# A change to a kernel

A Trainium2 kernel in Tile. Each change is traced through the code before it is run; then its result is given, and at the end why.

## The inputs

From the reference program:

~~~python
D_MODEL = 1024
BATCH = 1
SEQ = 256
DEPTH = 2
D_FF = 2816
HEAD_DIM = 64
N_Q_HEADS = 16
N_KV_HEADS = 2
Q_PER_KV = N_Q_HEADS // N_KV_HEADS
ATTN_WIDTH = N_Q_HEADS * HEAD_DIM
KV_WIDTH = N_KV_HEADS * HEAD_DIM
WINDOW = 128
ATTN_BLOCK = 128
SGU_CHUNK = 128
SGU_GROUPS = 8
SGU_GROUP_CH = 128
SGU_WIDTH = SGU_GROUPS * SGU_GROUP_CH
IN_SPLIT_SIZES = (ATTN_WIDTH, KV_WIDTH, KV_WIDTH, SGU_WIDTH, SGU_WIDTH, D_MODEL, D_MODEL)
IN_WIDTH = sum(IN_SPLIT_SIZES)
IN_SPLIT_POINTS = tuple(int(p) for p in np.cumsum(IN_SPLIT_SIZES)[:-1])
RMS_EPS = 1e-6
LN_EPS = 1e-5
MASK_VALUE = -1e30
kernel_name = "hybrid_swa_sink_gmlp_macaron_sandwich"
_drawn_inputs = setup_inputs
def setup_inputs(seed: int = 0) -> dict:
    key = jax.random.key(seed)
    ks = iter(jax.random.split(key, 32))
    f32 = jnp.float32
    def nrm(shape, fan_in, scale=1.0):
        return jax.random.normal(next(ks), shape, f32) * (scale * fan_in ** -0.5)
    def gain(shape):
        return 1.0 + 0.05 * jax.random.normal(next(ks), shape, f32)
    L, D = DEPTH, D_MODEL
    return {
        "x": jax.random.normal(next(ks), (BATCH, SEQ, D), f32),
        "ffn1_pre_g": gain((L, D)),
        "ffn1_w1": nrm((L, D, 2 * D_FF), D),
        "ffn1_w2": nrm((L, D_FF, D), D_FF),
        "ffn1_post_g": gain((L, D)),
        "mix_pre_g": gain((L, D)),
        "w_in": nrm((L, D, IN_WIDTH), D),
        "attn_sinks": 0.5 * jax.random.normal(next(ks), (L, N_Q_HEADS), f32),
        "sgu_ln_g": gain((L, SGU_WIDTH)),
        "sgu_ln_b": 0.02 * jax.random.normal(next(ks), (L, SGU_WIDTH), f32),
        "sgu_w": nrm((L, SGU_GROUPS, SGU_CHUNK, SGU_CHUNK), SGU_CHUNK, 0.5),
        "sgu_b": gain((L, SGU_GROUPS, SGU_CHUNK)),
        "w_attn_branch": nrm((L, ATTN_WIDTH, D), ATTN_WIDTH),
        "w_sgu_branch": nrm((L, SGU_WIDTH, D), SGU_WIDTH),
        "w_out": nrm((L, D, D), D),
        "mix_post_g": gain((L, D)),
        "ffn2_pre_g": gain((L, D)),
        "ffn2_w1": nrm((L, D, 2 * D_FF), D),
        "ffn2_w2": nrm((L, D_FF, D), D_FF),
        "ffn2_post_g": gain((L, D)),
    }
def setup_inputs(seed=0):
    import zlib
    import numpy as np
    out = dict(_drawn_inputs(seed))
    spreads = {}
    factors = {'attn_sinks': 4.665, 'sgu_ln_g': 3.855, 'sgu_ln_b': 8.0}
    for name, (base, spread) in spreads.items():
        noise = np.random.default_rng([zlib.crc32(name.encode()), seed]).standard_normal(out[name].shape)
        drawn = base * np.exp(spread * noise) if base else spread * noise
        out[name] = __import__('jax').numpy.asarray(drawn.astype(out[name].dtype))
    for name, factor in factors.items():
        out[name] = (out[name] * factor).astype(out[name].dtype)
    return out
~~~

## The kernel

This version passes the check below. Parts that the changes do not touch are left out, as marked.

~~~python
from contextlib import ExitStack
import concourse.bass as bass
import concourse.tile as tile
from concourse import mybir
from concourse._compat import with_exitstack
from concourse.masks import make_identity
F32 = mybir.dt.float32
F32R = mybir.dt.float32r
I32 = mybir.dt.int32
AF = mybir.ActivationFunctionType
ALU = mybir.AluOpType
PSUM = bass.MemoryType.PSUM
P = 128
D = 1024
KD = D // P
S = 256
NT = S // P
F = 2816
FC = F // P
FA = 4
DEPTH = 2
NH = 16
NKV = 2
HD = 64
G = 8
RMS_EPS = 1e-6
LN_EPS = 1e-5
MASK = -1e30
RING = 9
RAW = 4
STAG = 4
AHEAD = 7
HOLD = 4
LEAD = (9, 7, 5, 2)
LEAD_MIX = (6, 5, 4, 2)
AMONG = {1: "m8", 3: "n8"}
TURN = 1
TURN1 = 1
CUT = 128
WARM = (11, 8)
ATTEND = (14, 17, 20, 24, 27, 29)
GATING = (8, 10, 8, 11)
@with_exitstack
def trunk(ctx: ExitStack, tc: tile.TileContext, a: dict, out: bass.AP):
    nc = tc.nc
    def pool(name, bufs, **kw):
        return ctx.enter_context(tc.tile_pool(name=name, bufs=bufs, **kw))
    const = pool("const", 1)
    rawp = pool("raw", RAW)
    ring = pool("ring", RING)
    xtp = pool("xt", 1)
    m8 = pool("m8", 6)
    n8 = pool("n8", 2)
    t4 = pool("t4", 2)
    t2 = pool("t2", 6)
    kvp = pool("kv", 1)
    gp = pool("gp", 2)
# ... lines 58 to 63 left out
    def new(p, shape, tag, dt=F32, **kw):
        ids[0] += 1
        return p.tile(shape, dt, tag=tag, name=f"{tag}_{ids[0]}", **kw)
    def f(ap):
        return ap.bitcast(F32)
    def flat(ap):
        return ap.rearrange("p a b -> p (a b)")
    class Stream:
        def __init__(self):
            self.src, self.where = [], []
            self.raw, self.split = {}, {}
            self.loaded = self.ready = 0
            self.free = RING
        def add(self, src, where="ring"):
            self.src.append(src)
            self.where.append(where)
            return len(self.src) - 1
        def load(self, n):
            while self.loaded < min(n, len(self.src)):
                u = self.loaded
                self.raw[u] = new(rawp, [P, 1024], "raw")
                nc.sync.dma_start(self.raw[u], self.src[u])
                self.loaded += 1
        def upto(self, n, spare=0):
            while self.ready < min(n, len(self.src)):
                u = self.ready
                if self.where[u] == "ring":
                    if self.free <= spare:
                        return
                    self.free -= 1
                self.load(u + 1)
                if self.where[u] == "ring":
                    h, lo = new(ring, [P, 1024], "wh", F32R), new(ring, [P, 1024], "wl", F32R)
                else:
                    at = self.where[u]
                    both = new({"m8": m8, "n8": n8}[at], [P, 2, 1024], at, F32R)
                    h, lo = both[:, 0, :], both[:, 1, :]
                raw = self.raw.pop(u)
                nc.scalar.copy(h, raw)
                nc.vector.tensor_tensor(out=lo, in0=raw, in1=f(h), op=ALU.subtract)
                self.split[u] = (h, lo)
                self.ready += 1
                self.load(u + 1 + RAW)
        def __getitem__(self, u):
            self.upto(u + 1)
            return self.split[u]
        def done(self, u):
            self.free += self.where[u] == "ring"
    st = Stream()
    def split(h, lo, src):
        nc.scalar.copy(h, src)
        nc.vector.tensor_tensor(out=lo, in0=src, in1=f(h), op=ALU.subtract)
    def halves():
        return [slice(h * 512, (h + 1) * 512) for h in range(2)]
    def square(parts, h, src):
        junk = new(t2, [P, 512], "t2")
        nc.scalar.activation(junk, src, AF.Square, accum_out=parts[:, h:h + 1])
    def rsqrt(sums):
        ys, ws = [], []
        for v, k in sums:
            y = new(tiny, [P, 1], "ry")
            nc.vector.tensor_scalar(out=y.bitcast(I32), in0=v.bitcast(I32), scalar1=-0.5,
                                    scalar2=float(0x5F3759DF + (k << 23)), op0=ALU.mult, op1=ALU.add)
            ys.append(y)
        for v, k in sums:
            w = new(tiny, [P, 1], "rw")
            nc.vector.tensor_scalar(out=w, in0=v, scalar1=-0.5 / 4.0 ** k, scalar2=None, op0=ALU.mult)
            ws.append(w)
        for _ in range(3):
            ts = []
            for y, w in zip(ys, ws):
                t = new(tiny, [P, 1], "rt")
                nc.vector.scalar_tensor_tensor(out=t, in0=y, scalar=w, in1=y, op0=ALU.mult, op1=ALU.mult)
                ts.append(t)
            for i, t in enumerate(ts):
                y = new(tiny, [P, 1], "ry")
                nc.vector.scalar_tensor_tensor(out=y, in0=t, scalar=1.5, in1=ys[i], op0=ALU.add, op1=ALU.mult)
                ys[i] = y
        return ys
    def total(parts):
        v = new(tiny, [P, 1], "rv")
        nc.vector.scalar_tensor_tensor(out=v, in0=parts[:, 0:1], scalar=D * RMS_EPS, in1=parts[:, 1:2],
                                       op0=ALU.add, op1=ALU.add)
        return v
    def bank():
        return new(mm, [P, 512], "mm")
    def transpose4(src, c0):
        ps = bank().rearrange("p (a b) -> p a b", a=4)
        for k in range(4):
            nc.tensor.transpose(ps[:, k, :], src[:, (c0 + k) * P:(c0 + k + 1) * P], ident)
        return ps
    def rows_of(t):
        return slice(t * P, (t + 1) * P)
    def gain(name, l):
        g = new(gp, [P, D], "gain")
        nc.sync.dma_start(g, a[name][l:l + 1, :].partition_broadcast(P))
        return g
    def diagonal(rs):
        n = len(rs)
        dg = new(t2, [P, n, P], "t2")
        for i, r in enumerate(rs):
            nc.vector.tensor_scalar(out=dg[:, i, :], in0=ident, scalar1=r, scalar2=None, op0=ALU.mult)
        return dg
    def spread(dg):
        n = dg.shape[1]
        ps = bank()[:, 0:n * P]
        nc.tensor.matmul(ps, ones, flat(dg), start=True, stop=True)
        rb = new(t2, [P, n, P], "t2")
        nc.scalar.copy(flat(rb), ps)
        return rb
    def bc4(ap):
        return ap.unsqueeze(1).to_broadcast([P, 4, P])
    def passes(o, sh, sl, wh, wl, which, start, stop):
        every = ((sh, wh), (sh, wl), (sl, wh))
        for i in which:
            nc.tensor.matmul(o, every[i][0], every[i][1], start=start and i == 0, stop=stop and i == 2)
    def feature_major(o, u, ah, al):
        wh, wl = st[u]
        for k in range(KD):
            ks = slice(k * P, (k + 1) * P)
            nc.tensor.matmul(o, wh[:, ks], ah[:, k, :], start=(k == 0), stop=False)
            nc.tensor.matmul(o, wh[:, ks], al[:, k, :], start=False, stop=False)
            nc.tensor.matmul(o, wl[:, ks], ah[:, k, :], start=False, stop=(k == KD - 1))
        st.done(u)
    def feature_pair(o, u, both):
        wh, wl = st[u]
        wide = [(o, wh, flat(both[:, k]), k) for k in range(KD)]
        narrow = [(o[:, 0:S], wl, both[:, k, 0, :], k) for k in range(KD)]
        todo = wide[:-1] + narrow + wide[-1:]
        for i, (out_, w, x, k) in enumerate(todo):
            nc.tensor.matmul(out_, w[:, k * P:(k + 1) * P], x, start=(i == 0), stop=(i == len(todo) - 1))
        st.done(u)
    class FirstFFN:
        def __init__(self, l, i, early=()):
            self.units = list(early)
            for u in range(len(early), 8):
                self.units.append(st.add(a[f"ffn{i}_w1"][l, u], "m8" if u < HOLD else "ring"))
            self.o = [None, None]
        def begin(self, t):
            self.o[t] = [bank(), bank()]
        def steps(self, t, xth, xtl):
            def one(half, k, which=(0, 1, 2)):
                h, lo = st[self.units[half * 4 + k // 2]]
                ws = slice(k % 2 * 512, (k % 2 + 1) * 512)
                passes(self.o[t][half], xth[:, k, rows_of(t)], xtl[:, k, rows_of(t)], h[:, ws], lo[:, ws],
                       which, k == 0, k == KD - 1)
                if t == 1 and k % 2 and 2 in which:
                    st.done(self.units[half * 4 + k // 2])
            hi = [lambda k=k: one(0, k, (0, 1)) for k in range(4)]
            lo = [lambda k=k: one(0, k, (2,)) for k in range(4)]
            rest = [lambda h=h, k=k: one(h, k, (0, 1, 2)) for h in range(2) for k in range(4 * (1 - h), KD)]
            return hi, lo, rest, one
# ... lines 216 to 226 left out
            def turn():
                split(hts[0][0][:, 0:FA, rows_of(t)], hts[0][1][:, 0:FA, rows_of(t)], transpose4(hh, 0))
            return turn
    class FirstMix:
        def __init__(self, l):
            self.units = [st.add(a["w_in"][l, u], "m8" if u < HOLD else "ring") for u in range(10)]
            self.o = [None, None]
            self.kv = [None, None]
        def begin(self, t):
            self.o[t] = [bank(), bank()]
        def steps(self, t, xth, xtl):
            def one(k, which):
                h, lo = st[self.units[k]]
                for i in which:
                    for o, b in zip(self.o[t], halves()):
                        passes(o, xth[:, k, rows_of(t)], xtl[:, k, rows_of(t)], h[:, b], lo[:, b],
                               (i,), k == 0, k == KD - 1)
                if t == 1 and 2 in which:
                    st.done(self.units[k])
            def two(k):
                if k == 0:
                    self.kv[t] = bank()
                h, lo = st[self.units[8 + k // 4]]
                ws = slice(k % 4 * 256, (k % 4 + 1) * 256)
                passes(self.kv[t][:, 0:256], xth[:, k, rows_of(t)], xtl[:, k, rows_of(t)], h[:, ws], lo[:, ws],
                       (0, 1, 2), k == 0, k == KD - 1)
                if t == 1 and k % 4 == 3:
                    st.done(self.units[8 + k // 4])
            hi = [lambda k=k: one(k, (0, 1)) for k in range(4)]
            lo = [lambda k=k: one(k, (2,)) for k in range(4)]
            rest = [lambda k=k: one(k, (0, 1, 2)) for k in range(4, KD)] + [lambda k=k: two(k) for k in range(KD)]
            return hi, lo, rest
        late = 6
        def finish(self, t, r, kv):
            vs, vv, kth, ktl, lng, lnb = kv
            sc = 1.0 if r is None else r
            o2 = self.kv[t]
            kd = new(t2, [P, NKV, 2, HD], "t2")
            ksrc = o2[:, P:2 * P].rearrange("p (g d) -> p g d", g=NKV)
            for i in range(2):
                nc.vector.tensor_scalar(out=kd[:, :, i, :], in0=ksrc, scalar1=sc, scalar2=None, op0=ALU.mult)
            for o, b in zip(self.o[t], halves()):
                nc.scalar.activation(vs[:, t, b], o, AF.Gelu, scale=sc)
            vsrc = o2[:, 0:P].rearrange("p (g d) -> p g d", g=NKV)
            nc.scalar.activation(vv[:, t, :, 0, :], vsrc, AF.Copy, scale=sc)
            nc.vector.scalar_tensor_tensor(out=vv[:, t, :, 1, :], in0=vsrc, scalar=sc,
                                           in1=f(vv[:, t, :, 0, :]), op0=ALU.mult, op1=ALU.subtract)
            def turn():
                kp = bank()[:, 0:NKV * P].rearrange("p (a b) -> p a b", a=NKV)
                for g in range(NKV):
                    nc.tensor.transpose(kp[:, g, :], kd[:, g, :, :].rearrange("p r d -> p (r d)"), ident)
                nc.scalar.copy(kth[:, :, rows_of(t)], kp)
                for r in range(2):
                    b = slice(r * HD, (r + 1) * HD)
                    nc.vector.tensor_tensor(out=ktl[r][b, :, rows_of(t)], in0=kp[b], in1=f(kth[b, :, rows_of(t)]),
                                            op=ALU.subtract)
                sums = new(tiny2, [P, 2, 6], "st")
                for h in range(2):
                    nc.vector.bn_stats(sums[:, h, :], vs[:, t, h * 512:(h + 1) * 512])
                mv = new(tiny2, [P, 2], "mv")
                nc.vector.bn_aggr(mv, sums.rearrange("p a b -> p (a b)"))
                ve = new(tiny, [P, 1], "rv")
                nc.vector.tensor_scalar(out=ve, in0=mv[:, 1:2], scalar1=LN_EPS, scalar2=None, op0=ALU.add)
                rs, = rsqrt([(ve, 0)])
                nc.vector.tensor_scalar(out=vs[:, t, :], in0=vs[:, t, :], scalar1=mv[:, 0:1], scalar2=rs,
                                        op0=ALU.subtract, op1=ALU.mult)
                nc.gpsimd.tensor_tensor(out=vs[:, t, :], in0=vs[:, t, :], in1=lng, op=ALU.mult)
                nc.gpsimd.tensor_tensor(out=vs[:, t, :], in0=vs[:, t, :], in1=lnb, op=ALU.add)
            return turn
    def project(units, lhs, k_post, gpost, gpre, nxt, xt):
        n = len(units)
        n0 = n - STAG
        o = [[bank(), bank()] for _ in range(NT)]
        def one(t, c, h, b):
            lh, ll = lhs(c)
            wh, wl = st[units[c]]
            passes(o[t][h], lh[:, rows_of(t)], ll[:, rows_of(t)], wh[:, b], wl[:, b], (0, 1, 2), c == 0, c == n - 1)
        end = units[-1] + 1
        fence = end if nxt is None else nxt.first.units[-1] + 1
        lead = LEAD if n > KD else LEAD_MIX
        for c in range(n0):
            for t in range(NT):
                for h, b in enumerate(halves()):
                    one(t, c, h, b)
            st.done(units[c])
            left = n0 - 1 - c
            st.upto(min(end + lead[left], fence) if left < len(lead) else min(units[c] + AHEAD + 1, end))
        parts = [new(tiny2, [P, 2], "parts") for _ in range(NT)]
        og = [new(t4, [P, D], "t4") for _ in range(NT)]
        def measure(t, h):
            square(parts[t], h, o[t][h])
        def weigh_o(t, h):
            b = halves()[h]
            nc.vector.tensor_tensor(out=og[t][:, b], in0=o[t][h], in1=gpost[:, b], op=ALU.mult)
        def add(t, h, r):
            b = halves()[h]
            nc.vector.scalar_tensor_tensor(out=xs[t][:, b], in0=og[t][:, b], scalar=r, in1=xs[t][:, b],
                                           op0=ALU.mult, op1=ALU.add)
        def weigh_x(t, h):
            b = halves()[h]
            nc.vector.tensor_tensor(out=og[t][:, b], in0=xs[t][:, b], in1=gpre[:, b], op=ALU.mult)
        def scale(t, r):
            for b in halves():
                nc.vector.tensor_scalar(out=og[t][:, b], in0=og[t][:, b], scalar1=r, scalar2=None, op0=ALU.mult)
        def head(t, between=None):
            for h in range(2):
                for c in range(n0, n):
                    if h == 1 and c == n - TURN and between:
                        between()
                    one(t, c, h, halves()[h])
                    if t == h == 1:
                        st.done(units[c])
                measure(t, h)
                if h == 0:
                    weigh_o(t, 0)
        if nxt is None:
            root = new(tiny, [P, 1], "rb")
            nc.scalar.activation(root, ones[:, 0:1], AF.Sqrt)
            head(0)
            c = new(t2, [P, 512], "t2")
            nc.scalar.copy(c, o[0][1])
            nc.gpsimd.tensor_tensor(out=og[0][:, 512:D], in0=c, in1=gpost[:, 512:D], op=ALU.mult)
# ... lines 349 to 384 left out
        xth, xtl = xt
        first = nxt.first
        def turn(t, h):
            return transpose4(og[t], h * 4)
        def quarter(t, h):
            return og[t].rearrange("p (a b) -> p a b", a=KD)[:, h * 4:h * 4 + 4, :]
        def high(t, h, ps):
            nc.scalar.copy(xth[:, h * 4:h * 4 + 4, rows_of(t)], ps)
        def low(t, h, ps):
            at = (slice(None), slice(h * 4, h * 4 + 4), rows_of(t))
            nc.vector.tensor_tensor(out=xtl[at], in0=ps, in1=f(xth[at]), op=ALU.subtract)
# ... lines 396 to 403 left out
        def turn00():
            ps[0] = turn(0, 0)
            high(0, 0, ps[0])
# ... lines 407 to 409 left out
        hi, lo, rest = first.steps(0, xth, xtl)[:3]
# ... lines 411 to 446 left out
        hi, lo, rest = first.steps(1, xth, xtl)[:3]
# ... lines 448 to 460 left out
    class FFN:
        def __init__(self, l, i, early=()):
            self.l, self.i = l, i
            w1, w2 = a[f"ffn{i}_w1"][l], a[f"ffn{i}_w2"][l]
            self.first = FirstFFN(l, i, early)
            n = 2 * (FC - FA)
            self.cols = [st.add(w1[8 + u]) for u in range(n)]
            self.rows = [st.add(w2[u]) for u in range(FC)]
            self.into = None
            self.pre, self.post, self.k_post = f"ffn{i}_pre_g", f"ffn{i}_post_g", 4
        def prepare(self):
            self.into = [(new(m8, [P, 8, S], "m8", F32R), new(m8, [P, 8, S], "m8", F32R))]
        def lhs(self, c):
            return self.into[c // 8][0][:, c % 8, :], self.into[c // 8][1][:, c % 8, :]
        def middle(self, xt, xth, xtl, turn1, early):
            for _ in range(2):
                self.into.append((new(m8, [P, 8, S], "m8", F32R), new(m8, [P, 8, S], "m8", F32R)))
            for c in range(FA, FC):
                o = [bank(), bank()]
                us = self.cols[(c - FA) * 2:(c - FA) * 2 + 2]
                for half in range(2):
                    feature_pair(o[half], us[half], xt)
                if c == FA + 2:
                    turn1()
                s = new(t2, [P, 512], "t2")
                y = s.rearrange("p (a b) -> p a b", a=2)
                for half in range(2):
                    nc.scalar.copy(y[:, half, :], o[half][:, S:2 * S])
                    nc.vector.tensor_tensor(out=y[:, half, :], in0=o[half][:, 0:S], in1=y[:, half, :], op=ALU.add)
                    if half == 0:
                        nc.scalar.activation(y[:, 0, :], y[:, 0, :], AF.Silu)
                nc.vector.tensor_tensor(out=y[:, 1, :], in0=y[:, 0, :], in1=y[:, 1, :], op=ALU.mult)
                st.upto(us[1] + 1 + AHEAD)
                hh, hl = self.lhs(c)
                split(hh, hl, s[:, S:2 * S])
                if c == FA + 2:
                    early()
    class Mix:
        def __init__(self, l):
# ... lines 500 to 503 left out
            self.q = [st.add(w[10 + j]) for j in range(KD)]
            self.gb = [st.add(w[34 + j]) for j in range(KD)]
            self.sg = [st.add(a["w_sgu_branch"][l, j]) for j in range(KD)]
            self.ga = [st.add(w[26 + j]) for j in range(KD)]
            self.at = [st.add(a["w_attn_branch"][l, j]) for j in range(KD)]
            self.rows, self.among = [], []
            for j in range(KD):
                self.rows.append(st.add(a["w_out"][l, j]))
                if j in AMONG:
                    self.among.append(st.add(a["ffn2_w1"][l, len(self.among)], AMONG[j]))
            self.into = None
            self.pre, self.post, self.k_post = "mix_pre_g", "mix_post_g", 5
        def tables(self):
            l = self.l
            self.wt = new(lay, [P, G, P], "wt")
            nc.sync.dma_start(self.wt, a["sgu_w"][:, l])
            nc.gpsimd.affine_select(out=self.wt, in_=self.wt, compare_op=ALU.is_ge, fill=0.0, base=0,
                                    pattern=[[0, G], [1, P]], channel_multiplier=-1)
            self.sb = new(lay, [P, G, P], "sb")
            nc.sync.dma_start(self.sb, a["sgu_b"][l:l + 1].partition_broadcast(P))
        def prepare(self):
            vs = new(n8, [P, NT, D], "n8")
            vv = new(kvp, [P, NT, NKV, 2, HD], "vv", F32R)
            kth = new(kvp, [P, NKV, S], "kth", F32R)
            self.into = (vs, vv, kth, ktl, gain("sgu_ln_g", self.l), gain("sgu_ln_b", self.l))
        def lhs(self, c):
            return self.mh[:, c, :], self.ml[:, c, :]
        def gating(self, g):
            vs = self.into[0]
            ps = bank().rearrange("p (a b c) -> p a b c", a=2, b=NT)
            for i in range(2):
                for n in range(NT):
                    nc.tensor.matmul(ps[:, i, n, :], vs[:, n, (g + i) * P:(g + i + 1) * P], self.wt[:, g + i, :],
                                     start=True, stop=True)
            y = new(t2, [P, 2, NT, P], "t2")
            nc.vector.tensor_tensor(out=y, in0=ps, in1=self.sb[:, g:g + 2, :].unsqueeze(2).to_broadcast([P, 2, NT, P]),
                                    op=ALU.add)
            yf = y.rearrange("p a n t -> p a (n t)")
            nc.vector.tensor_tensor(out=yf, in0=yf, in1=self.ut[:, g:g + 2, :], op=ALU.mult)
            split(self.ysh[:, g:g + 2, :], self.ysl[:, g:g + 2, :], yf)
        def attend(self, g, n, heads):
            _, vv, kth, ktl = self.into[:4]
            l, qs_, yah, yal = self.l, self.qs, self.yah, self.yal
            nh = len(heads)
            order = heads[0::2] + heads[1::2]
            nk = (n + 1) * P
            qs = rows_of(n)
            half = nh // 2
            s = [bank().rearrange("p (a b) -> p a b", a=half) for _ in range(2)]
            for i in range(half):
                for r in range(2):
                    q_ = qs_[r][:, heads[0] // 2 + i, qs]
                    nc.tensor.matmul(s[r][:, i, :], q_, kth[:, g, 0:nk], start=True, stop=False)
                    nc.tensor.matmul(s[r][:, i, :], q_, ktl[r][:, g, 0:nk], start=False, stop=True)
            yield 2
            m = new(tiny2, [P, 8], "m")
            p = new(t4, [P, nh, nk], "t4")
            mk = mask.rearrange("p a b -> p (a b)")[:, 256 - nk:]
            for i, hd in enumerate(order):
                nc.vector.tensor_tensor_reduce(out=p[:, i, :], in0=s[i // half][:, i % half, :], in1=mk, scale=1.0,
                                               scalar=sinks[:, l, hd:hd + 1], op0=ALU.add, op1=ALU.max,
                                               accum_out=m[:, i:i + 1])
            nm = new(tiny2, [P, 8], "nm")
            nc.vector.tensor_scalar(out=nm[:, :nh], in0=m[:, :nh], scalar1=-1.0, scalar2=None, op0=ALU.mult)
            sk = new(tiny2, [P, 8], "sk")
            nc.vector.tensor_tensor(
                out=sk[:, :nh].rearrange("p (r j) -> p r j", r=2),
                in0=sinks[:, l, heads[0]:heads[0] + nh].rearrange("p (j r) -> p r j", r=2),
                in1=nm[:, :nh].rearrange("p (r j) -> p r j", r=2), op=ALU.add)
            sm = new(tiny2, [P, 8], "sm")
            for i in range(nh):
                nc.scalar.activation(p[:, i, :], p[:, i, :], AF.Exp, bias=nm[:, i:i + 1],
                                     accum_out=sm[:, i:i + 1])
            nc.scalar.activation(sk[:, :nh], sk[:, :nh], AF.Exp)
            yield 2
            dn = new(tiny2, [P, 8], "dn")
            nc.vector.tensor_tensor(out=dn[:, :nh], in0=sm[:, :nh], in1=sk[:, :nh], op=ALU.add)
            rd = new(tiny2, [P, 8], "rd")
            nc.vector.reciprocal(rd[:, :nh], dn[:, :nh])
            nc.gpsimd.tensor_tensor(out=p, in0=p, in1=rd[:, :nh].unsqueeze(2).to_broadcast([P, nh, nk]),
                                    op=ALU.mult)
            yield 3
            parts = []
            for i0 in range(0, half, 2):
                four = (i0, i0 + 1, half + i0, half + i0 + 1)
                for c in range(n + 1):
                    ps = bank()
                    for i, hd in enumerate(four):
                        nc.tensor.transpose(ps[:, i * P:(i + 1) * P], p[:, hd, c * P:(c + 1) * P], ident)
                    ph, pl = new(t2, [P, 512], "t2", F32R), new(t2, [P, 512], "t2", F32R)
                    split(ph, pl, ps)
                    parts.append((i0, c, ph, pl))
            yield 2
            outs = []
            for i0, c, ph, pl in parts:
                if c == 0:
                    o = bank()
                    outs.append((i0, o))
                v = vv[:, c, g].rearrange("p r d -> p (r d)")
                nc.tensor.matmul(o, v, ph, start=(c == 0), stop=False)
                nc.tensor.matmul(o, v, pl, start=False, stop=(c == n))
            yield 1
            for i0, o in outs:
                o = o.rearrange("p (a b) -> p a b", a=4)
                y0, y = new(t2, [P, 2, P], "t2"), new(t2, [P, 2, P], "t2")
                parity = [(slice(r * HD, (r + 1) * HD), slice((1 - r) * HD, (2 - r) * HD), slice(2 * r, 2 * r + 2))
                          for r in range(2)]
                for own, other, rs in parity:
                    nc.scalar.copy(y0[own], o[other, rs, :])
                for own, other, rs in parity:
                    nc.vector.tensor_tensor(out=y[own], in0=o[own, rs, :], in1=y0[own], op=ALU.add)
                js = slice(heads[0] // 2 + i0, heads[0] // 2 + i0 + 2)
                split(yah[:, js, qs], yal[:, js, qs], y)
        def middle(self, xt, xth, xtl, turn1, early):
            todo = {}
            now = [0]
            def at(slot, fn):
                todo.setdefault(slot, []).append(fn)
            def pairs(units, ah, al, evac):
                for j in range(KD):
                    for fn in todo.pop((now[0], 0), ()):
                        fn()
                    if j % 2 == 0:
                        o = bank().rearrange("p (a b) -> p a b", a=2)
                    feature_major(o[:, j % 2, :], units[j], ah, al)
                    for fn in todo.pop((now[0], 1), ()):
                        fn()
                    if units is self.at:
                        st.upto(self.rows[-1] + 1, 1)
                    else:
                        st.upto(units[j] + 1 + AHEAD)
                    if j % 2:
                        at((now[0] + 1, 1), lambda j=j, o=o: evac(j - 1, o))
                    now[0] += 1
            def drain():
                for k in sorted(todo):
                    for fn in todo.pop(k):
                        fn()
            self.ut = new(n8, [P, G, S], "n8")
            at((4, 0), turn1)
            at((5, 1), early)
            self.ysh, self.ysl = new(m8, [P, G, S], "m8", F32R), new(m8, [P, G, S], "m8", F32R)
            for i, slot in enumerate(GATING):
                at((slot, 0), lambda i=i: self.gating(2 * i))
            pairs(self.u, xth, xtl, lambda j, o: nc.scalar.activation(self.ut[:, j:j + 2, :], o, AF.Gelu))
            self.qs = new(m8, [P, KD, S], "m8", F32R), new(m8, [P, KD, S], "m8", F32R)
            self.yah, self.yal = new(m8, [P, KD, S], "m8", F32R), new(m8, [P, KD, S], "m8", F32R)
            def evac_q(j, o):
                js = slice(j, j + 2)
                own = [(self.qs[r], slice(r * HD, (r + 1) * HD), slice((1 - r) * HD, (2 - r) * HD)) for r in range(2)]
                for q, b, _ in own:
                    nc.scalar.mul(q[b, js, :], o[b], 0.125)
                for q, b, other in own:
                    nc.vector.scalar_tensor_tensor(out=q[other, js, :], in0=o[b], scalar=0.125,
                                                   in1=f(q[b, js, :]), op0=ALU.mult, op1=ALU.subtract)
            calls = []
            for g in range(NKV):
                h0 = g * 8
                calls.append((g, 0, list(range(h0, h0 + 8))))
                for i0 in range(0, 8, 4):
                    calls.append((g, 1, list(range(h0 + i0, h0 + i0 + 4))))
            def go(gen):
                wait = next(gen, None)
                if wait is not None:
                    at((now[0] + wait, 0), lambda: go(gen))
            for slot, call in zip(ATTEND, calls):
                at((slot, 0), lambda call=call: go(self.attend(*call)))
            pairs(self.q, xth, xtl, evac_q)
            gb = new(n8, [P, KD, S], "n8")
            pairs(self.gb, xth, xtl, lambda j, o: nc.scalar.copy(gb[:, j:j + 2, :], o))
            so = new(n8, [P, KD, S], "n8")
            pairs(self.sg, self.ysh, self.ysl, lambda j, o: nc.scalar.copy(so[:, j:j + 2, :], o))
            ga = new(m8, [P, KD, S], "m8")
            pairs(self.ga, xth, xtl, lambda j, o: nc.scalar.copy(ga[:, j:j + 2, :], o))
            def gates():
                for gt in (gb, ga):
                    for h in range(2):
                        hs = slice(h * 4, h * 4 + 4)
                        nc.scalar.activation(gt[:, hs, :], gt[:, hs, :], AF.Sigmoid)
                        if gt is gb:
                            nc.gpsimd.tensor_tensor(out=so[:, hs, :], in0=so[:, hs, :], in1=gb[:, hs, :],
                                                    op=ALU.mult)
            at((now[0], 1), gates)
            self.mh, self.ml = new(m8, [P, KD, S], "m8", F32R), new(m8, [P, KD, S], "m8", F32R)
            def merge(j, o):
                js = slice(j, j + 2)
                y = new(t2, [P, 2, S], "t2")
                nc.vector.tensor_tensor(out=y, in0=o, in1=ga[:, js, :], op=ALU.mult)
                nc.gpsimd.tensor_tensor(out=y, in0=y, in1=so[:, js, :], op=ALU.add)
                split(self.mh[:, js, :], self.ml[:, js, :], y)
            pairs(self.at, self.yah, self.yal, merge)
            drain()
    subs = []
    for l in range(DEPTH):
        subs += [FFN(l, 1), Mix(l)]
        subs.append(FFN(l, 2, subs[-1].among))
    ident = new(const, [P, P], "ident")
    make_identity(nc, ident)
# ... lines 702 to 711 left out
    ones = new(const, [P, P], "ones")
    nc.gpsimd.memset(ones, 1.0)
    mask = new(const, [P, 2, P], "mask")
    nc.gpsimd.memset(mask, 0.0)
    nc.gpsimd.affine_select(out=mask[:, 0, :], in_=mask[:, 0, :], compare_op=ALU.is_gt, fill=MASK,
                            base=0, pattern=[[1, P]], channel_multiplier=-1)
    nc.gpsimd.affine_select(out=mask[:, 1, :], in_=mask[:, 1, :], compare_op=ALU.is_ge, fill=MASK,
                            base=0, pattern=[[-1, P]], channel_multiplier=1)
    ktl = [new(const, [P, NKV, S], f"ktl{r}", F32R) for r in range(2)]
    for k in ktl:
        nc.gpsimd.memset(f(k), 0.0)
    first = subs[0].first
    xu = new(n8, [P, KD, S], "n8", F32R), new(n8, [P, KD, S], "n8", F32R)
    xg = [new(t4, [P, KD, P], "t4") for _ in range(NT)]
    def quarter0(t, h):
        return slice(None), slice(h * 4, h * 4 + 4), rows_of(t)
    def weigh(t, h, ps):
        ks = slice(h * 4, h * 4 + 4)
        nc.vector.tensor_tensor(out=xg[t][:, ks, :], in0=ps, in1=g0[:, ks].unsqueeze(2).to_broadcast([P, 4, P]),
                                op=ALU.mult)
    def high0(x, t, h):
        nc.scalar.copy(x[0][quarter0(t, h)], xg[t][:, h * 4:h * 4 + 4, :])
    def low0(x, t, h):
        nc.vector.tensor_tensor(out=x[1][quarter0(t, h)], in0=xg[t][:, h * 4:h * 4 + 4, :],
                                in1=f(x[0][quarter0(t, h)]), op=ALU.subtract)
    one = []
    for t in range(NT):
        first.begin(t)
        one.append(first.steps(t, *xu)[3])
    def units(u, tiles=range(NT)):
        for t in tiles:
            for k in range(2):
                one[t](u // 4, u % 4 * 2 + k)
    def part(u, t, which):
        for k in range(2):
            one[t](u // 4, u % 4 * 2 + k, which)
    def warm(n):
        for _ in range(n):
            nc.tensor.transpose(cold[:, 0:P], ident, ident)
# ... lines 751 to 789 left out
    st.upto(6)
    units(3)
    st.upto(8)
    units(4)
    rb = spread(dg)
    both = new(xtp, [P, KD, 2, S], "xt", F32R)
    xt = both[:, :, 0, :], both[:, :, 1, :]
    for t in range(NT):
        for h in range(2):
            ks = slice(h * 4, h * 4 + 4)
            nc.vector.tensor_tensor(out=xg[t][:, ks, :], in0=xg[t][:, ks, :], in1=bc4(rb[:, t, :]), op=ALU.mult)
            high0(xt, t, h)
            low0(xt, t, h)
        st.upto(9 + t)
        units(5 + t)
    units(7)
    st.upto(8 + AHEAD)
    subs[0].prepare()
    turns = [first.finish(t, r01[t], subs[0].into) for t in range(NT)]
    def turn1():
        for turn in turns:
            turn()
    for i, sub in enumerate(subs):
        last = i == len(subs) - 1
        nxt = None if last else subs[i + 1]
        gains = []
        def early():
            gains.append(gain(sub.post, i // 3))
            if not last:
                gains.append(gain(nxt.pre, (i + 1) // 3))
            if i == 0:
                nc.sync.dma_start(sinks, a["attn_sinks"].unsqueeze(0).partition_broadcast(P))
            if isinstance(nxt, Mix):
                nxt.tables()
        sub.middle(both, *xt, turn1, early)
        turn1 = project(sub.rows, sub.lhs, sub.k_post, gains[0], None if last else gains[1], nxt, xt)
def kernel(**inputs):
    import numpy as np
    import concourse.bacc as bacc
    from concourse.bass_utils import run_bass_kernel_spmd
    L = DEPTH
    src = {k: np.asarray(v) for k, v in inputs.items()}
    def cols(w):
        n = w.shape[2] // P
        return w.reshape(L, KD, P, n, P).transpose(0, 3, 2, 1, 4).reshape(L, n, P, KD * P)
    def rows(w, k):
        n = w.shape[2]
        m = w.shape[1] // P // k
        return w.reshape(L, m, k, P, n).transpose(0, 1, 3, 2, 4).reshape(L, m, P, k * n)
    arrays = {"x": src["x"].reshape(S, D)}
    for i in (1, 2):
        w1 = src[f"ffn{i}_w1"]
        g, u = w1[:, :, :F], w1[:, :, F:]
        na = FA * P
        b = np.stack([cols(g[:, :, na:]), cols(u[:, :, na:])], axis=2)
        arrays[f"ffn{i}_w1"] = np.concatenate(
            [rows(g[:, :, :na], 2), rows(u[:, :, :na], 2), b.reshape(L, -1, P, KD * P)], axis=1)
        arrays[f"ffn{i}_w2"] = src[f"ffn{i}_w2"].reshape(L, FC, P, D)
        for s in ("pre_g", "post_g"):
            arrays[f"ffn{i}_{s}"] = src[f"ffn{i}_{s}"]
    q, k, v, u, vs, ga, gb = np.split(src["w_in"], np.cumsum([1024, 128, 128, 1024, 1024, 1024]), axis=2)
    arrays["w_in"] = np.concatenate(
        [rows(vs, 1), rows(np.concatenate([v, k], axis=2), 4), cols(q), cols(u), cols(ga), cols(gb)], axis=1)
    arrays["w_attn_branch"] = cols(src["w_attn_branch"])
    arrays["w_sgu_branch"] = cols(src["w_sgu_branch"])
    arrays["w_out"] = rows(src["w_out"], 1)
    arrays["mix_pre_g"], arrays["mix_post_g"] = src["mix_pre_g"], src["mix_post_g"]
    arrays["attn_sinks"] = src["attn_sinks"]
    for s in ("sgu_ln_g", "sgu_ln_b"):
        arrays[s] = src[s]
    arrays["gain0"] = src["ffn1_pre_g"][0].reshape(KD, P).T
    arrays["sgu_w"] = src["sgu_w"].transpose(3, 0, 1, 2)
    arrays["sgu_b"] = src["sgu_b"]
    arrays = {f"in_{n}": np.ascontiguousarray(x) for n, x in arrays.items()}
    nc = bacc.Bacc("TRN2", target_bir_lowering=False, num_devices=1, dynamic_dma_scratch_size=256)
    args = {n[3:]: nc.dram_tensor(n, x.shape, F32, kind="ExternalInput").ap() for n, x in arrays.items()}
    out = nc.dram_tensor("out", (S, D), F32, kind="ExternalOutput").ap()
    with tile.TileContext(nc) as tc:
        trunk(tc, args, out)
    r = run_bass_kernel_spmd(nc, [arrays], core_ids=[0])
    return r.results[0]["out"].reshape(1, S, D)
~~~

## The check

Each version is built for the chip and then run in the instruction-level simulator with its race detector on. The run must end, and the outputs must be finite and agree with the reference within bounds. A version can fail by a data race, a semaphore race, a deadlock, NaN or inf, wrong values, a read of memory that it has not written, or a refusal by the build. The simulator fills memory that was never written with NaN and refuses most reads of bytes that still belong to an earlier tile. Tile gives a tile its slot at its first write; tiles of one tag take their slots in the order in which the code first writes them, while other ready work may be reordered; a deadlock over slots is found when the kernel is built.

## Change 1, to the kernel above

~~~diff
--- before.py
+++ after.py
@@ -32,14 +32,14 @@
 AHEAD = 7
 HOLD = 4
 LEAD = (9, 7, 5, 2)
-LEAD_MIX = (6, 5, 4, 2)
+LEAD_MIX = (6, 5, 4, 3)
 AMONG = {1: "m8", 3: "n8"}
 TURN = 1
 TURN1 = 1
 CUT = 128
 WARM = (11, 8)
-ATTEND = (14, 17, 20, 24, 27, 29)
-GATING = (8, 10, 8, 11)
+ATTEND = (27, 32, 38, 44, 50, 56)
+GATING = (9, 10, 11, 12)
 @with_exitstack
 def trunk(ctx: ExitStack, tc: tile.TileContext, a: dict, out: bass.AP):
     nc = tc.nc
@@ -74,6 +74,7 @@
             self.raw, self.split = {}, {}
             self.loaded = self.ready = 0
             self.free = RING
+            self.rest = None
         def add(self, src, where="ring"):
             self.src.append(src)
             self.where.append(where)
@@ -98,14 +99,22 @@
                     at = self.where[u]
                     both = new({"m8": m8, "n8": n8}[at], [P, 2, 1024], at, F32R)
                     h, lo = both[:, 0, :], both[:, 1, :]
-                raw = self.raw.pop(u)
-                nc.scalar.copy(h, raw)
-                nc.vector.tensor_tensor(out=lo, in0=raw, in1=f(h), op=ALU.subtract)
+                nc.scalar.copy(h, self.raw[u])
                 self.split[u] = (h, lo)
                 self.ready += 1
+                self.low()
+                self.rest = u
+        def low(self):
+            if self.rest is not None:
+                u = self.rest
+                self.rest = None
+                h, lo = self.split[u]
+                nc.vector.tensor_tensor(out=lo, in0=self.raw.pop(u), in1=f(h), op=ALU.subtract)
                 self.load(u + 1 + RAW)
         def __getitem__(self, u):
             self.upto(u + 1)
+            if self.rest == u:
+                self.low()
             return self.split[u]
         def done(self, u):
             self.free += self.where[u] == "ring"
@@ -288,12 +297,12 @@
                 ve = new(tiny, [P, 1], "rv")
                 nc.vector.tensor_scalar(out=ve, in0=mv[:, 1:2], scalar1=LN_EPS, scalar2=None, op0=ALU.add)
                 rs, = rsqrt([(ve, 0)])
-                nc.vector.tensor_scalar(out=vs[:, t, :], in0=vs[:, t, :], scalar1=mv[:, 0:1], scalar2=rs,
-                                        op0=ALU.subtract, op1=ALU.mult)
-                nc.gpsimd.tensor_tensor(out=vs[:, t, :], in0=vs[:, t, :], in1=lng, op=ALU.mult)
-                nc.gpsimd.tensor_tensor(out=vs[:, t, :], in0=vs[:, t, :], in1=lnb, op=ALU.add)
+                nc.vector.scalar_tensor_tensor(out=vs[:, t, :], in0=vs[:, t, :], scalar=mv[:, 0:1], in1=lng,
+                                               op0=ALU.subtract, op1=ALU.mult)
+                nc.vector.scalar_tensor_tensor(out=vs[:, t, :], in0=vs[:, t, :], scalar=rs, in1=lnb,
+                                               op0=ALU.mult, op1=ALU.add)
             return turn
-    def project(units, lhs, k_post, gpost, gpre, nxt, xt):
+    def project(units, lhs, k_post, gpost, gpre, nxt, xt, behind=None):
         n = len(units)
         n0 = n - STAG
         o = [[bank(), bank()] for _ in range(NT)]
@@ -305,10 +314,14 @@
         fence = end if nxt is None else nxt.first.units[-1] + 1
         lead = LEAD if n > KD else LEAD_MIX
         for c in range(n0):
+            if behind:
+                behind(c, 0)
             for t in range(NT):
                 for h, b in enumerate(halves()):
                     one(t, c, h, b)
             st.done(units[c])
+            if behind:
+                behind(c, 1)
             left = n0 - 1 - c
             st.upto(min(end + lead[left], fence) if left < len(lead) else min(units[c] + AHEAD + 1, end))
         parts = [new(tiny2, [P, 2], "parts") for _ in range(NT)]
@@ -535,12 +548,17 @@
                 for n in range(NT):
                     nc.tensor.matmul(ps[:, i, n, :], vs[:, n, (g + i) * P:(g + i + 1) * P], self.wt[:, g + i, :],
                                      start=True, stop=True)
+            yield 1
             y = new(t2, [P, 2, NT, P], "t2")
             nc.vector.tensor_tensor(out=y, in0=ps, in1=self.sb[:, g:g + 2, :].unsqueeze(2).to_broadcast([P, 2, NT, P]),
                                     op=ALU.add)
             yf = y.rearrange("p a n t -> p a (n t)")
             nc.vector.tensor_tensor(out=yf, in0=yf, in1=self.ut[:, g:g + 2, :], op=ALU.mult)
-            split(self.ysh[:, g:g + 2, :], self.ysl[:, g:g + 2, :], yf)
+            yield 1
+            nc.scalar.copy(self.ysh[:, g:g + 2, :], yf)
+            yield 1
+            nc.vector.tensor_tensor(out=self.ysl[:, g:g + 2, :], in0=yf, in1=f(self.ysh[:, g:g + 2, :]),
+                                    op=ALU.subtract)
         def attend(self, g, n, heads):
             _, vv, kth, ktl = self.into[:4]
             l, qs_, yah, yal = self.l, self.qs, self.yah, self.yal
@@ -555,7 +573,7 @@
                     q_ = qs_[r][:, heads[0] // 2 + i, qs]
                     nc.tensor.matmul(s[r][:, i, :], q_, kth[:, g, 0:nk], start=True, stop=False)
                     nc.tensor.matmul(s[r][:, i, :], q_, ktl[r][:, g, 0:nk], start=False, stop=True)
-            yield 2
+            yield 3
             m = new(tiny2, [P, 8], "m")
             p = new(t4, [P, nh, nk], "t4")
             mk = mask.rearrange("p a b -> p (a b)")[:, 256 - nk:]
@@ -570,55 +588,64 @@
                 out=sk[:, :nh].rearrange("p (r j) -> p r j", r=2),
                 in0=sinks[:, l, heads[0]:heads[0] + nh].rearrange("p (j r) -> p r j", r=2),
                 in1=nm[:, :nh].rearrange("p (r j) -> p r j", r=2), op=ALU.add)
+            yield 1
             sm = new(tiny2, [P, 8], "sm")
             for i in range(nh):
                 nc.scalar.activation(p[:, i, :], p[:, i, :], AF.Exp, bias=nm[:, i:i + 1],
                                      accum_out=sm[:, i:i + 1])
             nc.scalar.activation(sk[:, :nh], sk[:, :nh], AF.Exp)
-            yield 2
+            yield 3
             dn = new(tiny2, [P, 8], "dn")
             nc.vector.tensor_tensor(out=dn[:, :nh], in0=sm[:, :nh], in1=sk[:, :nh], op=ALU.add)
             rd = new(tiny2, [P, 8], "rd")
             nc.vector.reciprocal(rd[:, :nh], dn[:, :nh])
             nc.gpsimd.tensor_tensor(out=p, in0=p, in1=rd[:, :nh].unsqueeze(2).to_broadcast([P, nh, nk]),
                                     op=ALU.mult)
-            yield 3
+            yield 4
             parts = []
-            for i0 in range(0, half, 2):
-                four = (i0, i0 + 1, half + i0, half + i0 + 1)
+            for i0 in range(0, nh, 4):
                 for c in range(n + 1):
                     ps = bank()
-                    for i, hd in enumerate(four):
+                    for i, hd in enumerate(range(i0, i0 + 4)):
                         nc.tensor.transpose(ps[:, i * P:(i + 1) * P], p[:, hd, c * P:(c + 1) * P], ident)
                     ph, pl = new(t2, [P, 512], "t2", F32R), new(t2, [P, 512], "t2", F32R)
                     split(ph, pl, ps)
                     parts.append((i0, c, ph, pl))
-            yield 2
+            yield 5
             outs = []
             for i0, c, ph, pl in parts:
                 if c == 0:
                     o = bank()
-                    outs.append((i0, o))
+                    outs.append((i0, o.rearrange("p (a b) -> p a b", a=4)))
                 v = vv[:, c, g].rearrange("p r d -> p (r d)")
                 nc.tensor.matmul(o, v, ph, start=(c == 0), stop=False)
                 nc.tensor.matmul(o, v, pl, start=False, stop=(c == n))
+            yield 2
+            y0, y = [new(t2, [P, half, P], "t2") for _ in range(2)]
+            sides = []
+            for r in range(2):
+                i0, o = outs[r % len(outs)]
+                at = r * half - i0
+                sides.append((slice(r * HD, (r + 1) * HD), slice((1 - r) * HD, (2 - r) * HD), o[:, at:at + half, :]))
+            for own, other, o in sides:
+                nc.scalar.copy(y0[own], o[other])
             yield 1
-            for i0, o in outs:
-                o = o.rearrange("p (a b) -> p a b", a=4)
-                y0, y = new(t2, [P, 2, P], "t2"), new(t2, [P, 2, P], "t2")
-                parity = [(slice(r * HD, (r + 1) * HD), slice((1 - r) * HD, (2 - r) * HD), slice(2 * r, 2 * r + 2))
-                          for r in range(2)]
-                for own, other, rs in parity:
-                    nc.scalar.copy(y0[own], o[other, rs, :])
-                for own, other, rs in parity:
-                    nc.vector.tensor_tensor(out=y[own], in0=o[own, rs, :], in1=y0[own], op=ALU.add)
-                js = slice(heads[0] // 2 + i0, heads[0] // 2 + i0 + 2)
-                split(yah[:, js, qs], yal[:, js, qs], y)
+            for own, other, o in sides:
+                nc.vector.tensor_tensor(out=y[own], in0=o[own], in1=y0[own], op=ALU.add)
+            yield 1
+            js = slice(heads[0] // 2, heads[0] // 2 + half)
+            nc.scalar.copy(yah[:, js, qs], y)
+            yield 1
+            nc.vector.tensor_tensor(out=yal[:, js, qs], in0=y, in1=f(yah[:, js, qs]), op=ALU.subtract)
         def middle(self, xt, xth, xtl, turn1, early):
             todo = {}
             now = [0]
             def at(slot, fn):
                 todo.setdefault(slot, []).append(fn)
+            def go(gen, half):
+                wait = next(gen, None)
+                if wait is not None:
+                    at(divmod(half + wait, 2), lambda: go(gen, half + wait))
             def pairs(units, ah, al, evac):
                 for j in range(KD):
                     for fn in todo.pop((now[0], 0), ()):
@@ -633,19 +660,19 @@
                     else:
                         st.upto(units[j] + 1 + AHEAD)
                     if j % 2:
-                        at((now[0] + 1, 1), lambda j=j, o=o: evac(j - 1, o))
+                        half = 2 * now[0] + 3
+                        at(divmod(half, 2), lambda j=j, o=o, half=half: go(evac(j - 1, o), half))
                     now[0] += 1
-            def drain():
-                for k in sorted(todo):
-                    for fn in todo.pop(k):
-                        fn()
             self.ut = new(n8, [P, G, S], "n8")
             at((4, 0), turn1)
             at((5, 1), early)
             self.ysh, self.ysl = new(m8, [P, G, S], "m8", F32R), new(m8, [P, G, S], "m8", F32R)
             for i, slot in enumerate(GATING):
-                at((slot, 0), lambda i=i: self.gating(2 * i))
-            pairs(self.u, xth, xtl, lambda j, o: nc.scalar.activation(self.ut[:, j:j + 2, :], o, AF.Gelu))
+                at((slot, 0), lambda i=i, slot=slot: go(self.gating(2 * i), 2 * slot))
+            def to(dst, j, o, func=AF.Copy):
+                nc.scalar.activation(dst[:, j:j + 2, :], o, func)
+                yield from ()
+            pairs(self.u, xth, xtl, lambda j, o: to(self.ut, j, o, AF.Gelu))
             self.qs = new(m8, [P, KD, S], "m8", F32R), new(m8, [P, KD, S], "m8", F32R)
             self.yah, self.yal = new(m8, [P, KD, S], "m8", F32R), new(m8, [P, KD, S], "m8", F32R)
             def evac_q(j, o):
@@ -653,6 +680,7 @@
                 own = [(self.qs[r], slice(r * HD, (r + 1) * HD), slice((1 - r) * HD, (2 - r) * HD)) for r in range(2)]
                 for q, b, _ in own:
                     nc.scalar.mul(q[b, js, :], o[b], 0.125)
+                yield 1
                 for q, b, other in own:
                     nc.vector.scalar_tensor_tensor(out=q[other, js, :], in0=o[b], scalar=0.125,
                                                    in1=f(q[b, js, :]), op0=ALU.mult, op1=ALU.subtract)
@@ -662,19 +690,15 @@
                 calls.append((g, 0, list(range(h0, h0 + 8))))
                 for i0 in range(0, 8, 4):
                     calls.append((g, 1, list(range(h0 + i0, h0 + i0 + 4))))
-            def go(gen):
-                wait = next(gen, None)
-                if wait is not None:
-                    at((now[0] + wait, 0), lambda: go(gen))
-            for slot, call in zip(ATTEND, calls):
-                at((slot, 0), lambda call=call: go(self.attend(*call)))
+            for half, call in zip(ATTEND, calls):
+                at(divmod(half, 2), lambda half=half, call=call: go(self.attend(*call), half))
             pairs(self.q, xth, xtl, evac_q)
             gb = new(n8, [P, KD, S], "n8")
-            pairs(self.gb, xth, xtl, lambda j, o: nc.scalar.copy(gb[:, j:j + 2, :], o))
+            pairs(self.gb, xth, xtl, lambda j, o: to(gb, j, o))
             so = new(n8, [P, KD, S], "n8")
-            pairs(self.sg, self.ysh, self.ysl, lambda j, o: nc.scalar.copy(so[:, j:j + 2, :], o))
+            pairs(self.sg, self.ysh, self.ysl, lambda j, o: to(so, j, o))
             ga = new(m8, [P, KD, S], "m8")
-            pairs(self.ga, xth, xtl, lambda j, o: nc.scalar.copy(ga[:, j:j + 2, :], o))
+            pairs(self.ga, xth, xtl, lambda j, o: to(ga, j, o))
             def gates():
                 for gt in (gb, ga):
                     for h in range(2):
@@ -690,9 +714,15 @@
                 y = new(t2, [P, 2, S], "t2")
                 nc.vector.tensor_tensor(out=y, in0=o, in1=ga[:, js, :], op=ALU.mult)
                 nc.gpsimd.tensor_tensor(out=y, in0=y, in1=so[:, js, :], op=ALU.add)
-                split(self.mh[:, js, :], self.ml[:, js, :], y)
+                yield 2
+                nc.scalar.copy(self.mh[:, js, :], y)
+                yield 1
+                nc.vector.tensor_tensor(out=self.ml[:, js, :], in0=y, in1=f(self.mh[:, js, :]), op=ALU.subtract)
             pairs(self.at, self.yah, self.yal, merge)
-            drain()
+            def behind(c, part):
+                for fn in todo.pop((now[0] + c, part), ()):
+                    fn()
+            return behind
     subs = []
     for l in range(DEPTH):
         subs += [FFN(l, 1), Mix(l)]
@@ -821,8 +851,8 @@
                 nc.sync.dma_start(sinks, a["attn_sinks"].unsqueeze(0).partition_broadcast(P))
             if isinstance(nxt, Mix):
                 nxt.tables()
-        sub.middle(both, *xt, turn1, early)
-        turn1 = project(sub.rows, sub.lhs, sub.k_post, gains[0], None if last else gains[1], nxt, xt)
+        behind = sub.middle(both, *xt, turn1, early)
+        turn1 = project(sub.rows, sub.lhs, sub.k_post, gains[0], None if last else gains[1], nxt, xt, behind)
 def kernel(**inputs):
     import numpy as np
     import concourse.bacc as bacc
~~~

### Trace

1. The diff, hunk by hunk.
- Constants: `LEAD_MIX[3]` 2→3; `ATTEND` now counts half-slots; `GATING` (9..12).
- `Stream`: `rest`, `low()`; the `wl` subtract and `load` move one unit later; tags `raw` (4), `wh`/`wl` (9), `m8`, `n8`.
- `turn`: the layer norm becomes two VectorE `scalar_tensor_tensor` on `vs`.
- `project`: `behind(c, 0/1)` around each `c < n0`.
- `gating`: three yields; `y` (`t2`, 6 slots), `ysh`, `ysl`.
- `attend`: new yields, heads grouped by `range(i0, i0 + 4)`, one `y0`, `y` pair of `[P, half, P]`; `t2`, `t4` (2), `mm`.
- `middle`: `go(gen, half)`, generator evacuations, `drain` removed, `behind` returned.

2. `low()`. In `upto` for unit u: copy `h(u)`, then `low()` for u−1 (subtract, pop raw, `load(u + RAW)`), then `rest = u`. Live raws after copy u are u−1..u+2; u+3 is loaded only after the subtract that frees u−1, so 4 fit in `RAW = 4`. Can a matmul read an unwritten `lo`? `__getitem__` has `if self.rest == u: self.low()`, and any u below `rest` was finished already. Closed.

3. Layer norm. `(vs − mean)·lng`, then `·rs + lnb`, equals the old result, since `rs` is one value per partition. All operands are SBUF from partition 0, legal on VectorE.

4. Slot map: u 0–7, q 8–15, gb 16–23, sg 24–31, ga 32–39, at 40–47; half = 2·slot + part. Evacuation of pair (j−1, j) at slot s starts at half 2s+3.
- `ut` pairs are written at halves 5, 9, 13, 17. Gating i starts at 18, 20, 22, 24 and ends three halves later, 27 at most; `sg` starts at 48. `turn1` finishes `vs` at (4,0).
- `qs` pairs: q slots 9, 11, 13, 15 give mul at 21, 25, 29, 33 and subtract at 22, 26, 30, 34.
- Call 0 (half 27) reads chunks 0–3, done at 26. Call 3 (44) reads 4–7, done at 34.
- `so` pairs at 53..65, `ga` at 69..81; `gates` is registered at (40,1), after the last `ga` evacuation. In order.

5. Tail without `drain`. `merge` starts at 85, 89, 93, 97; copies at 87, 91, 95, 99; subtracts at 88, 92, 96, 100. With `now[0] = 48`, `behind` covers `c = 0..3` (`n0 = 8 − 4`), halves 96–103. Half 96 writes `ml[4:6]`; 97, 99, 100 write `mh/ml[6:8]`. `lhs(c)` for c ≤ 3 reads chunks written by 92; chunks 4–7 are read in `head`, after c = 3. Nothing stays in `todo`. FFN returns None and `if behind` skips it.

6. Attend offsets from start a: scores a; reduce a+3; exp a+4; normalise a+7; transposes a+11; PV a+16; `y0` a+18; add a+19; `yah` a+20; `yal` a+21. The last call ends at 56+21 = 77, before `at` reads `yah` at slot 40 (after half 80).

7. Indexing. nh = 8, n = 0: `order` is evens then odds; `i0 = 0` holds 4 even heads, `i0 = 4` the odd ones. r=0: `outs[0]`, at 0; r=1: `outs[1]`, at = 4−4 = 0, width 4. `y[0:64, i]` is head 2i, `y[64:128, i]` head 2i+1, `js` 4 chunks. nh = 4, n = 1: one `o`, r=0 columns 0:2, r=1 at = 2, columns 2:4, as the old `parity`. `y` of `[P,4,128]` fp32 is 2 KiB per partition, the size `t2` already holds. Both halves of `y0` and `y` are written before use.

8. `t4` (2 slots). `p` lives a+3..a+11: 30–38, 35–43, 41–49, 47–55, 53–61, 59–67. Two at most.

9. `t2` (6 slots): does the longer life overflow it? Each call makes 4 tiles `ph/pl` at a+11, read at a+16; `y0` lives a+18..a+19, `y` a+19..a+21.
- Call 0: parts 38–43, `y0` 45–46, `y` 46–48.
- Call 1: parts 43–48, `y0` 50–51, `y` 51–53.
- Call 2: parts 49–54, `y0` 56, `y` 57–59. Call 3: parts 55–60, `y` to 65. Call 4: parts 61–66, `y` to 71. Call 5: parts 67–72.
At half 43 both call 0's PV and call 1's transposes run. Call 0's step was registered at half 38 (its a+11); call 1's was registered at 39 (a+7). So PV of call 0 is written first and frees 4 slots before call 1's four are written. At 46–48: 4 parts + `y0` + `y` = 6, exactly full. Half 49: `y` of call 0 ended at 48, call 1's parts at 48. Halves 50–53: 4 + 2 = 6. Later calls are 6 apart: parts(k) end at a+16, parts(k+1) begin at a+17. The peak is 6, and no write waits on a later reader. Gating's `y` (19–21... 25–27) overlaps at most 2 and ends before 38. `merge`'s `y` lives 3 halves, 85–100; `square`'s `junk` comes after.

10. PSUM `mm`; its pool line is left out. Late in `project`, `first.begin`'s 2 banks, `FirstMix`'s `kv` bank and 4 transposes are held together, so at least 7, and PSUM has 8. In `middle`, a pair bank lives from slot s−1 to half 2s+3 (+1 for q): 2 live at times. Scores 2 banks a..a+3; transposes 2 banks, freed by the split in the same half; PV 1–2 banks a+16..a+19. At half 43–46: pairs 2, call 0 PV 2, call 1 transposes 2 (freed at 43), call 3 scores 2 from 44: 6 at a time. At 38–41: pairs 2, scores 2, transposes 2. At 60–63 call 3's PV 2, transposes 2, pairs 2. In `project`, 4 banks plus the last `at` bank until half 97: 5.

11. `m8`/`n8` lives. `AMONG` units: `among[0]` in `m8` after `rows[1]`, `among[1]` in `n8` after `rows[3]`, split during `at` by `st.upto(self.rows[-1] + 1, 1)`. `m8` live then: `yah`, `yal`, `ga`, `mh`, `ml`, plus one: 6; `ysh/ysl` and `qs` ended earlier (`qs` at 56, `ga` first written at 69; live at 69: `yah`, `yal`, `ga`). `n8`: `so` plus the slot of `gb`, freed by `gates` at (40,1) before that `upto`. `gb` is first written at half 37 with `vs`, `ut` ended by 27. In `project`, the next first's `m8` units: `early` holds 2, units 2, 3 are `m8`. Does the deferred merge block them? The order is `rows` with `among`, then FFN units 2.. from `end`. At c = 0, `left = 3`, target `end + 3` after `behind(0,1)`, where merge has read `ga` (97). Live: `mh`, `ml`, `among[0]`, two new: 5 once `yah`, `yal`, `ga` are released by earlier code. Ring units remain gated by `self.free`. `mh[6:8]` writes go to tiles first written at 87. No cycle.

12. Weighing. No read precedes its write in code order, the head mapping matches, and Tile supplies the waits for every moved instruction. The tightest place is `t2` at halves 43–48: it closes because `yield 5` registers call 0's PV at half 38, ahead of call 1's `yield 4` at 39, with a peak of exactly 6. The remaining risk is a slot deadlock in `mm` or `tiny2`, whose depths are left out. The version is expected to pass.

Verdict before the run: it passes the check (chance of passing: 77 in 100).

### Result

The version passed the check. It also gave the right result on a Trainium2 chip.

## Why change 1 passed

A near version read memory that it had not written, or went out of bounds:

~~~text
RuntimeError: Attempt to read data for sbuf tensor m8_496_2559 (id: 432) accessed memory that's potentially conflicting with
  - m8_104_453 (line 66, id: 99)
~~~

From that version to this one:

~~~diff
--- before.py
+++ after.py
@@ -39,5 +39,5 @@
 CUT = 128
 WARM = (11, 8)
-ATTEND = (13, 16, 19, 22, 25, 28)
+ATTEND = (27, 32, 38, 44, 50, 56)
 GATING = (9, 10, 11, 12)
 @with_exitstack
@@ -691,6 +691,6 @@
                 for i0 in range(0, 8, 4):
                     calls.append((g, 1, list(range(h0 + i0, h0 + i0 + 4))))
-            for slot, call in zip(ATTEND, calls):
-                at((slot, 0), lambda slot=slot, call=call: go(self.attend(*call), 2 * slot))
+            for half, call in zip(ATTEND, calls):
+                at(divmod(half, 2), lambda half=half, call=call: go(self.attend(*call), half))
             pairs(self.q, xth, xtl, evac_q)
             gb = new(n8, [P, KD, S], "n8")
~~~

The margin that the near version lost is the first `attend` call against `evac_q`. The new `yield 1` splits the writing of `self.qs`: `nc.scalar.mul(q[b, js, :], ...)` fills 64 partitions, and the subtract into `q[other, js, :]` fills the other 64 one half-slot later. For chunks 2 and 3 (slot 11, `half = 2 * now[0] + 3`) these fall at halves 25 and 26. Call 0 reads `qs_[r][:, heads[0] // 2 + i, qs]`, chunks 0 to 3, on all 128 partitions.

The rule comes from the code: each `todo` list runs in the order of registration, and a read sees only writes traced before it. `ATTEND[0] = 27` with `divmod(half, 2)` puts call 0 at (13, 1), after the subtract at (13, 0).

The near version placed it at slot 13, part 0, which is half 26. The call was registered before `pairs(self.q, ...)`, the subtract only at half 25, so the score matmuls came first. They read partitions that still belonged to an earlier `m8` tile. The message says `m8_496_2559` conflicts with `m8_104_453`; the two versions differ only in the start of call 0 (half 26 against 27; the other calls start at 32, 38, 44, 50 and 56 in both), and the only `m8` tiles that its score matmuls read are `self.qs`. The original kernel wrote both halves at (12, 1) and attended from slot 14. The near version on a chip: not run.

The trace in hindsight. The forecast was right. Step 4 decided it: "Call 0 (half 27) reads chunks 0–3, done at 26". Step 12 ranked `t2` as tightest and passed over this margin of one half-slot.

Step 5: "97, 99, 100 write `mh/ml[6:8]`" is false; 97 writes `y`, 99 `mh`, 100 `ml`. Step 9: "At 46–48: 4 parts + `y0` + `y` = 6" holds at 46 alone, with 5 at 47 and 48; "Halves 50–53: 4 + 2 = 6" holds at 51 alone, with 5 otherwise. The peak of 6 stands.

Step 10's "at least 7" banks rested on left-out lines. The pass settles that the `mm` and `tiny2` depths suffice.

To carry over. When a `yield` defers the second write of a tile in a hand-scheduled Tile kernel, recompute the step at which each region is complete and check that its first reader is traced later. Where both fall in the same step, the order of registration decides which is traced first.
